# Two-layer transformer forward pass with memory attention and expert routing

A Trainium2 kernel in raw Bass, and a series of changes to it. Each change is traced through the code, then its result is given.

The kernel runs two transformer layers over two tiles of 128 rows: stick-breaking attention with a dense feed-forward in layer 0, differential attention with routed experts in layer 1, and memory attention in both. SP streams weight blocks into six raw slots; the Activation and vector engines split them into `w_hi` and `w_lo` in three slots, and PE multiplies the parts into PSUM. Normalised activations in `nat` are transposed by PE through two spare PSUM banks in a fixed fill order, read as a high part by Activation and as a low part by the vector engine. The pool builds constants and computes inverse roots for the norms. Counting semaphores such as `rstd_ready`, `nat_ready`, `fill_ready`, `spare_taken`, `acc_taken` and `w_used` order the engines, and `link` makes an engine wait for its own previous step.

## The inputs

The reference program's inputs, by name, type and shape:

~~~text
x: float32 [1, 256, 1024]
mem: float32 [1, 256, 1024]
positions: int32 [1, 256]
attn_norm: float32 [2, 1024]
w_in: float32 [2, 1024, 2560]
w_out: float32 [2, 1024, 1024]
mem_norm: float32 [1024]
w_mem_kv: float32 [2, 1024, 512]
mem_q_norm: float32 [2, 64]
mem_k_norm: float32 [2, 64]
diff_q_norm: float32 [1, 64]
diff_k_norm: float32 [1, 64]
diff_lambda: float32 [1, 4, 64]
diff_subln: float32 [1, 128]
ffn_norm: float32 [2, 1024]
dense_w_gate_up: float32 [1, 1024, 5632]
dense_w_down: float32 [1, 2816, 1024]
w_router: float32 [1, 1024, 8]
moe_w_gate_up: float32 [1, 8, 1024, 7168]
moe_w_down: float32 [1, 8, 3584, 1024]
~~~

## The kernel

This version passes the check below. Parts that the changes do not touch are left out, as marked.

~~~python
import math
from contextlib import ExitStack
import numpy as np
import concourse.bass as bass
from concourse import mybir
ALU = mybir.AluOpType
ACT = mybir.ActivationFunctionType
AX = mybir.AxisListType
F32 = mybir.dt.float32
F32R = mybir.dt.float32r
BF16 = mybir.dt.bfloat16
I32 = mybir.dt.int32
P = 128
BANK = 512
RAW_SLOTS = 6
SPLIT_SLOTS = 3
AHEAD = 2
HEAD = 64
ROPE = HEAD // 4
ROPE_THETA = 500000.0
EPS = 1e-6
NEG_BIG = -2.0 ** 100
def build(nc, x_in, mem, positions, attn_norm, w_in, w_out, mem_norm, w_mem_kv, mem_q_norm, mem_k_norm,
          diff_q_norm, diff_k_norm, diff_lambda, diff_subln, ffn_norm, dense_w_gate_up, dense_w_down,
          w_router, moe_w_gate_up, moe_w_down, out):
    _, S, D = x_in.shape
    TILES = S // P
    KD = D // P
    MIX = 3 * D // 4
    WIN = w_in.shape[2]
    FF = dense_w_down.shape[1]
    E = w_router.shape[2]
    FE = moe_w_down.shape[2]
    HALF = BANK // 2
    SCALE = float(HEAD) ** -0.5
    LAM_INIT = 0.8 - 0.6 * math.exp(-0.3 * 1)
    BLOCK = 4 * BANK
    QKW = 2 * MIX
    NSB = MIX // HEAD
    NDIFF = MIX // (2 * HEAD)
    NMEM = (D - MIX) // HEAD
    IN_GROUPS = WIN // BANK
    FF_GROUPS = FF // HALF
    FE_GROUPS = FE // BANK
    assert TILES == 2 and MIX == 768 and WIN == 5 * BANK and FF % HALF == 0 and FE % BANK == 0 and D == 2 * BANK
    BLK_IN, BLK_OUT = [0, 0], [0, 0]
# ... lines 47 to 53 left out
    BLK_MOE = n
    GU_BLOCKS = 4 * FE_GROUPS
    DOWN_BLOCKS = FE // P // 2
    TURN_BLOCKS = GU_BLOCKS + DOWN_BLOCKS
    assert TURN_BLOCKS % RAW_SLOTS == 0 and TURN_BLOCKS % SPLIT_SLOTS == 0
    UNITS = [NSB + NMEM, NDIFF + NMEM]
    LOGIT, REST, FIRST, SECOND, MASK, PLACE1, TMP = range(7)
    MIXED = [BLK_MEM, BLK_OUT[1]]
    PIECES = 4 * (BLK_OUT[0] - BLK_MEM)
    PIECE_AT = {2: [0, 1], 3: [2, 3], **{i: [i] for i in range(4, PIECES)}}
    SPLIT_AT = [3, 7, 11, 15]
    LAG = 2
    STEP_FILLS = [{0: [("qk0", 1), ("memT", 0), ("memT", 1)], 1: [("memT", 2), ("memT", 3)], 2: [("qk0", 2)], 4: [("qk0", 3)],
                   6: [("qk0", 4)], 8: [("qk0", 5)], 10: [("qk0", 6)], 11: [("km", 0)]},
                  {0: [("qk1", 1)], 1: [("qk1", 2)], 2: [("qk1", 3)], 3: [("qk1", 4)], 4: [("qk1", 5), ("km", 1)],
                   6: [("qk1", 6)]}]
    fills = []
    for l in range(2):
        fills += [(f"xT{l}", f) for f in range(4)] + [(f"qk{l}", 0)]
        for s in range(UNITS[l] + LAG):
            fills += STEP_FILLS[l].get(s, []) + ([(f"w{l}", s - LAG)] if s >= LAG else [])
        fills += [(f"oT{l}", f) for f in range(4)] + [(f"fT{l}", f) for f in range(4)]
        fills += [("hT", j) for j in range(FF_GROUPS)] if l == 0 else []
    fills += [("gather", f) for f in range(4)]
    FILL = {name: i for i, name in enumerate(fills)}
    FILL_MOE = len(fills)
    TURN_FILLS = 1 + FE_GROUPS + 4 + 4
    assert TURN_FILLS % 2 == 0
    GATHER_AT = [GU_BLOCKS + 3 + 2 * f for f in range(4)]
    MAX_EXTRA = TILES * S // (P + 1)
    ctx = ExitStack()
    with ctx:
        def sb(name, shape, dt=F32, to=None):
            return (to or ctx).enter_context(nc.sbuf_tensor(name, shape, dt))
        def sem(name):
            return ctx.enter_context(nc.semaphore(name))
# ... lines 90 to 155 left out
        ps = ctx.enter_context(nc.psum_tensor("ps", [P, 8, BANK], F32))
        SPARE = 4
        OUT = 6
# ... lines 159 to 186 left out
        def chain(eng, own):
            done = [0]
            def link(ins):
                done[0] += 1
                ins.then_inc(own, 1)
                eng.wait_ge(own, done[0])
            return link
        def taken(eng, f):
            eng.wait_ge(spare_taken[f % 2], f // 2 + 1)
# ... lines 196 to 202 left out
        ACC = {name: (p, sum(q == p for _, q in groups[:i])) for i, (name, p) in enumerate(groups)}
        def group_taken(eng, name):
            p, uses = ACC[name]
            eng.wait_ge(acc_taken[p], uses + 1)
        ACC_MOE = [sum(q == p for _, q in groups) for p in range(2)]
        ACC_TURN = [(FE_GROUPS + 1) // 2, FE_GROUPS // 2]
        NORMS = {"qm0": 0, "km0": 1, "km1": 2, "q": 3, "k": 4, "qm1": 5, "sub": 6}
        NORM_N = [2 * NMEM] * 3 + [2 * 2 * NDIFF] * 2 + [2 * NMEM, 2 * NDIFF]
        NORM_W = [HEAD] * 6 + [2 * HEAD]
        def score_banks(l, u, half):
            z = ps[:, u % 2 if l == 0 else 2 * (u % 2) + half, :]
            return z[:, 0:P], z[:, P:3 * P]
        def memory_scores(l, u):
            return ps[:, u % 2 * (l + 1), :]
        block = ctx.enter_context(nc.Block())
        def rows(w, k0, kn, c0, cn):
            return w[k0 * P:(k0 + kn) * P, c0:c0 + cn].rearrange("(k p) n -> p k n", p=P)
        def halves(slot):
            v = slot.rearrange("p (k h n) -> p k h n", k=4, h=2)
            return v[:, :, 0, :], v[:, :, 1, :]
# ... lines 223 to 233 left out
        def raw_count(n):
            return 16 * sum(len(dense[m]) for m in range(n % RAW_SLOTS, n + 1, RAW_SLOTS))
        RAW_MOE = [16 * (1 + sum(len(dense[m]) for m in range(s, BLK_MOE, RAW_SLOTS))) for s in range(RAW_SLOTS)]
# ... lines 237 to 244 left out
        def _(sp):
# ... lines 246 to 248 left out
            for b, parts in enumerate(dense):
# ... lines 250 to 252 left out
                for h, src in parts:
                    dst = slot.rearrange("p (k n) -> p k n", n=src.shape[2]) if h is None else halves(slot)[h]
                    sp.dma_start(dst, src).then_inc(raw_landed[b % RAW_SLOTS], 16)
                if b == SPLIT_SLOTS - 1:
                    sp.dma_start(proj[:, :, 0:D], mem.rearrange("b (t p) d -> p (b t) d", p=P)).then_inc(mem_landed, 16)
# ... lines 258 to 288 left out
        def _(pe):
            def spare(f):
                if f >= 2:
                    taken(pe, f - 2)
                return ps[:, SPARE + f % 2, :]
            def product(dst, hi, lo, slot, c0, cn, first, last):
                pe.matmul(dst, hi, w_hi[:, slot, c0:c0 + cn], start=first, stop=False)
                pe.matmul(dst, lo, w_hi[:, slot, c0:c0 + cn], start=False, stop=False)
                return pe.matmul(dst, hi, w_lo[:, slot, c0:c0 + cn], start=False, stop=last)
            def acc_free(name):
                p, uses = ACC[name]
                if uses:
                    pe.wait_ge(acc_taken[p], uses)
                return p
# ... lines 303 to 335 left out
            def fill_nat(name, f):
                bank = spare(FILL[(name, f)])
                t, c0 = f // 2, 4 * (f % 2)
                for j in range(4):
                    mm = pe.transpose(bank[:, j * P:(j + 1) * P], nat[:, t, (c0 + j) * P:(c0 + j + 1) * P], ident[:])
                mm.then_inc(fill_ready, 1)
            def first_block(name, tile_ready, b, tile_block):
                for t in range(TILES):
                    tile_ready(t)
                    fill_nat(name, 2 * t)
                    fill_nat(name, 2 * t + 1)
                    if t == 0:
                        pe.wait_ge(lo_ready, b + 1)
                    taken(pe, FILL[(name, 2 * t)])
                    mm = tile_block(t)
                mm.then_inc(w_used, 1)
            def all_taken(name):
                for f in (2, 3):
                    taken(pe, FILL[(name, f)])
# ... lines 355 to 388 left out
            def attention(l):
# ... lines 390 to 414 left out
                def turn(u):
                    bank = spare(FILL[(f"w{l}", u)])
                    if u < n_mix:
                        pe.wait_ge(att_ready, l * NSB + u + 1)
                    else:
                        pe.wait_ge(z_taken[u % 2], (base + u) // 2 + 1)
                    for j in range(3 if u < n_mix else 4):
                        mm = pe.transpose(bank[:, j * P:(j + 1) * P], att[:, u % 2, j * P:(j + 1) * P], ident[:])
                    mm.then_inc(fill_ready, 1)
                def values(u):
                    taken(pe, FILL[(f"w{l}", u)])
                    if base + u >= 2:
                        pe.wait_ge(head_taken, base + u - 1)
                    n = HEAD * (l + 1) if u < n_mix else HEAD
                    for t in range(TILES):
                        if u < n_mix:
                            parts = [[(0, 0)], [(1, 0), (2, 1)]][t]
                            v = proj[:, :, QKW + n * u:QKW + n * (u + 1)]
                        else:
                            parts = [(2 * t, 0), (2 * t + 1, 1)]
                            v = vm[:, l, :, n * (u - n_mix):n * (u - n_mix + 1)]
                        for j, s in parts:
                            mm = pe.matmul(ps[:, OUT + u % 2, t * n:(t + 1) * n], att_t[:, u % 2, j * P:(j + 1) * P],
                                           v[:, s, :], start=(j == parts[0][0]), stop=(j == parts[-1][0]))
                    mm.then_inc(head_ready, 1)
                step_fill(l, f"qk{l}", 0)
                for s in range(U + LAG + 1):
# ... lines 442 to 445 left out
                    if s < U:
                        scores(s)
                    for i in PIECE_AT.get(s, []) if l == 0 else []:
                        piece(i)
                    if l == 1 and 0 <= s - LAG < U:
                        turn(s - LAG)
                    if s > LAG:
                        values(s - LAG - 1)
            pe.wait_ge(consts_ready, 1)
            for l in range(2):
                acc_free(f"in{l}.0")
                first_block(f"xT{l}", lambda t: pe.wait_ge(nat_ready, [0, 3][l] * TILES + t + 1), BLK_IN[l],
                            lambda t: group_tile(BLK_IN[l], BLK_IN[l], f"in{l}.", t))
                for f in (1, 3):
                    taken(pe, FILL[(f"xT{l}", f)])
                for b in range(BLK_IN[l] + 1, MIXED[l]):
                    group_block(b, BLK_IN[l], f"in{l}.")
                for g in (3, 4):
                    group_taken(pe, f"in{l}.{g}")
                if l == 1:
                    pe.wait_ge(heads_normed, 6)
                attention(l)
                pe.wait_ge(head_taken, sum(UNITS[:l + 1]))
                if l == 1:
                    pe.wait_ge(heads_normed, 8)
                for p in range(2):
                    acc_free(f"out{l}.{p}")
                first_block(f"oT{l}", lambda t: None, BLK_OUT[l],
# ... lines 474 to 527 left out
            def gather(f, bank):
                part = (n_hi, n_lo)[f % 2]
                for j in range(4):
                    k = f // 2 * 4 + j
                    for t in range(TILES):
                        mm = pe.matmul(bank[:, j * P:(j + 1) * P], part[:, t, k * P:(k + 1) * P], pick[:, t, :],
                                       start=(t == 0), stop=(t == TILES - 1))
                mm.then_inc(fill_ready, 1)
            pe.wait_ge(n_ready, 1)
            pe.wait_ge(pick_ready, 1)
            for f in range(4):
                gather(f, spare(FILL[("gather", f)]))
            for f in (0, 1):
                taken(pe, FILL[("gather", f)])
            pe.wait_ge(table_ready, 1)
            turns = pe.value_load(table_i[0:1, 0:1], min_val=E, max_val=E + MAX_EXTRA)
            with pe.Fori(0, turns) as i:
                def turn_taken(f):
                    n = FILL_MOE + f
                    pe.wait_ge(spare_taken[n % 2], i * (TURN_FILLS // 2) + (n // 2 + 1))
                def turn_spare(f):
                    turn_taken(f - 2)
                    return ps[:, SPARE + (FILL_MOE + f) % 2, :]
# ... lines 551 to 604 left out
        def _(act):
            link = chain(act, act_step)
            split_at = [0]
            def split(n, turn=None):
                wait_raw(act, n, turn)
                if turn is None:
                    if n >= SPLIT_SLOTS:
                        act.wait_ge(w_used, n - SPLIT_SLOTS + 1)
                else:
                    act.wait_ge(w_used, turn * TURN_BLOCKS + (n - SPLIT_SLOTS + 1))
                act.copy(w_hi[:, n % SPLIT_SLOTS, :], raw[:, n % RAW_SLOTS, :]).then_inc(hi_ready, 1)
            def split_to(n):
                while split_at[0] < n:
                    split(split_at[0])
                    split_at[0] += 1
            def squares(s, src, t):
                if s + t:
                    act.wait_ge(squares_ready, TILES * s + t)
                act.activation(sil[:].rearrange("p a n -> p (a n)"), src[:, t, :], ACT.Square,
                               accum_out=norm_r[:, s, 0, t:t + 1]).then_inc(squares_ready, 1)
            def take_hi(f, dst, want_used=None):
                act.wait_ge(fill_ready, f + 1)
                act.copy(dst, ps[:, SPARE + f % 2, 0:BANK].rearrange("p (a n) -> p a n", a=dst.shape[1])).then_inc(fill_hi, 1)
            def take_nat(name, f):
                t, c0 = f // 2, 4 * (f % 2)
                take_hi(FILL[(name, f)], t_hi[:, c0:c0 + 4, t * P:(t + 1) * P])
            def split_nat(name):
                for f in range(4):
                    take_nat(name, f)
            def norm_and_split(s, added, name, b):
                for t in range(TILES):
                    group_taken(act, f"{added}{t}")
                    squares(s, x, t)
                    if t == 1:
                        split_to(b + SPLIT_SLOTS)
                    for f in (2 * t, 2 * t + 1):
                        take_nat(name, f)
            act.wait_ge(pool_step, 1)
            act.activation(stat[:, 0, 0, :], minus_half[:, 0:4], ACT.Square)
            for t in range(TILES):
                act.wait_ge(x_landed[t], 16)
                squares(0, x, t)
            def bcast(dst, src):
                act.dma_start(dst, src).then_inc(small_landed, 16)
            for l in range(2):
                bcast(head_gain[:, l, :], mem_k_norm[l].partition_broadcast(P))
                bcast(memq_gain[:, l, :], mem_q_norm[l].partition_broadcast(P))
            bcast(diff_gain[:, 0, :], diff_q_norm[0].partition_broadcast(P))
            bcast(diff_gain[:, 1, :], diff_k_norm[0].partition_broadcast(P))
            bcast(sub_gain[:], diff_subln[0].partition_broadcast(P))
            bcast(lam4[:], diff_lambda[0].partition_broadcast(P))
            with nc.allow_non_contiguous_dma(reason="one position a partition"):
                bcast(pos_i[:], positions.rearrange("b (t p) -> p (b t)", p=P))
            bcast(wr[:], w_router[0].rearrange("(k p) e -> p k e", p=P))
            def unit(l, u):
                n_mix, base, p = UNITS[l] - NMEM, l * UNITS[0], u % 2
                a = att[:, p, :]
                if u >= 2:
                    act.wait_ge(fill_ready, FILL[(f"w{l}", u - 2)] + 1)
                if u < n_mix and l == 0:
                    act.wait_ge(z_ready, base + u + 1)
                    act.activation(a[:, 0:3 * P], ps[:, p, 0:3 * P], ACT.Sigmoid, scale=SCALE)
                    act.activation(a[:, 3 * P:6 * P], ps[:, p, 0:3 * P], ACT.Sigmoid, scale=-SCALE)\
                       .then_inc(z_taken[p], 1)
                elif u < n_mix:
                    act.wait_ge(max_ready, NMEM * l + u + 1)
                    for half in range(2):
                        for t, (c0, c1) in enumerate([(0, P), (P, 3 * P)]):
                            v = a[:, half * 3 * P + c0:half * 3 * P + c1]
                            ins = act.activation(v, score_banks(1, u, half)[t], ACT.Exp, scale=SCALE, bias=stat[:, u % 4, 0, 2 * half + t:2 * half + t + 1],
                                                 accum_out=stat[:, u % 4, 1, 2 * half + t:2 * half + t + 1])
                    ins.then_inc(z_taken[p], 1)
                else:
                    act.wait_ge(max_ready, [u - n_mix, NMEM + u][l] + 1)
                    for t in range(TILES):
                        ins = act.activation(a[:, t * S:(t + 1) * S], memory_scores(l, u)[:, t * S:(t + 1) * S], ACT.Exp,
                                             scale=SCALE, bias=stat[:, u % 4, 0, t:t + 1], accum_out=stat[:, u % 4, 1, t:t + 1])
                    ins.then_inc(z_taken[p], 1)
            def take_weights(l, u):
                f = FILL[(f"w{l}", u)]
                act.wait_ge(fill_ready, f + 1)
                if l * UNITS[0] + u >= 2:
                    act.wait_ge(head_ready, l * UNITS[0] + u - 1)
                n = 3 * P if u < UNITS[l] - NMEM else 4 * P
                act.copy(att_t[:, u % 2, 0:n], ps[:, SPARE + f % 2, 0:n]).then_inc(spare_taken[f % 2], 1)
            def take_step_fills(l, s):
                for name, c in STEP_FILLS[l].get(s, []):
                    f = FILL[(name, c)]
                    if name == "memT":
                        take_nat(name, c)
                    elif name != "km" and c % 2 == 0:
                        act.wait_ge(fill_ready, f + 1)
                        act.copy(qk_t[:, c, :], ps[:, SPARE + f % 2, :]).then_inc(spare_taken[f % 2], 1)
            def take_memory(m):
                act.wait_ge(w_used, BLK_MEM + 2 * m + 2)
                kv = ps[:, 2:4, :]
                act.copy(km[:, m, :, :], kv[:, :, 0:4 * HEAD]).then_inc(km_copied, 1)
                act.copy(vm[:, m, :, :], kv[:, :, 4 * HEAD:8 * HEAD]).then_inc(acc_taken[1], 1)
            for l in range(2):
                if l == 0:
                    split_to(1)
                    for f in range(4):
                        take_nat("xT0", f)
                        if f % 2:
                            split_to(1 + (f + 1) // 2)
                for b in range(BLK_IN[l], MIXED[l]):
                    split_to(b + 1 + AHEAD)
                    g, half = divmod(b - BLK_IN[l], 2)
                    if l == 0 and b == 0:
                        act.wait_ge(mem_landed, 16)
                        for t in range(TILES):
                            squares(1, proj[:, :, 0:D], t)
                        act.wait_ge(nat_ready, 2 * TILES)
                    if l == 0 and b == 4:
                        act.wait_ge(small_landed, 16 * 10)
                        act.copy(wr_split[:, :, 0:E], wr[:]).then_inc(wr_hi_ready, 1)
                        act.wait_ge(lam_sums, 1)
                        act.activation(lam[:, 2:4], lam[:, 0:2], ACT.Exp).then_inc(lam_exp, 1)
                    if l == 0 and b == 6:
                        act.wait_ge(ang_ready, 1)
                        act.activation(ang[:, 4, :, :], ang[:, 2, :, :], ACT.Sin)
                        act.activation(ang[:, 5, :, :], ang[:, 3, :, :], ACT.Sin).then_inc(rope_ready, 1)
                    if half and (l == 1 or g % 2 == 0):
                        p, _ = ACC[f"in{l}.{g}"]
                        act.wait_ge(w_used, b + 1)
                        act.copy(proj[:, :, g * BANK:(g + 1) * BANK], ps[:, 2 * p:2 * p + 2, :]).then_inc(acc_taken[p], 1)
                split_to(MIXED[l] + SPLIT_SLOTS)
                f = FILL[(f"qk{l}", 0)]
                act.wait_ge(fill_ready, f + 1)
                act.copy(qk_t[:, 0, :], ps[:, SPARE + f % 2, :]).then_inc(spare_taken[f % 2], 1)
                for s in range(UNITS[l] + LAG):
                    take_step_fills(l, s)
# ... lines 737 to 759 left out
                        act.activation(sil[:, j % 2, :].rearrange("p (t n) -> p t n", t=2),
                                       ps[:, 2 * p:2 * p + 2, 0:HALF], ACT.Silu).then_inc(sil_ready, 1)
                    j, odd = divmod(bb - 4, 2)
                    if odd == 0 and 0 <= j < FF_GROUPS:
                        take_hi(FILL[("hT", j)], h_hi[:, 2 * j:2 * j + 2, :])
                norm_and_split(3, "fd", "xT1", BLK_IN[1])
            act.copy(n_hi[:], nat[:]).then_inc(n_hi_ready, 1)
            act.activation(stat[:, 0, 0, :], minus_half[:, 0:4], ACT.Exp)
            act.wait_ge(gap_ready, 1)
            act.activation(gap[:, 1, :], gap[:, 0, :], ACT.Exp).then_inc(gap_exp, 1)
            def take_gather(f, k):
                act.copy(g_hi[:, k:k + 4, :], ps[:, SPARE + f % 2, :].rearrange("p (a n) -> p a n", a=4))\
                   .then_inc(spare_taken[f % 2], 1)
            for f in (0, 2):
                F = FILL[("gather", f)]
# ... lines 775 to 778 left out
            with act.Fori(0, turns) as i:
                def filled(f):
                    act.wait_ge(fill_ready, i * TURN_FILLS + (FILL_MOE + f + 1))
# ... lines 782 to 801 left out
                for h in range(2):
                    act.wait_ge(y_scaled, i * 2 + (h + 1))
                    act.copy(y_hi[:, h * BANK:(h + 1) * BANK], sil[:, h, :]).then_inc(y_hi_ready, 1)
                split(BLK_MOE + TURN_BLOCKS - 1 + SPLIT_SLOTS, i)
                act.wait_ge(y_lo_ready, i * 2 + 2)
        @block.vector
        def _(dve):
            link = chain(dve, dve_step)
            split_at = [0]
            def split(n, turn=None):
# ... lines 812 to 815 left out
                dve.tensor_tensor(w_lo[:, n % SPLIT_SLOTS, :], raw[:, n % RAW_SLOTS, :],
                                  w_hi[:, n % SPLIT_SLOTS, :].bitcast(F32), ALU.subtract).then_inc(lo_ready, 1)
            def split_to(n):
                while split_at[0] < n:
                    split(split_at[0])
                    split_at[0] += 1
            def norm(s, src, t):
                if t == 0:
                    dve.wait_ge(gain_landed, 16 * (s + 1))
# ... lines 825 to 827 left out
            his = [0]
            def take_lo(f, dst, hi):
                his[0] += 1
                dve.wait_ge(fill_hi, his[0])
                dve.tensor_tensor(dst, ps[:, SPARE + f % 2, 0:BANK].rearrange("p (a n) -> p a n", a=dst.shape[1]),
                                  hi.bitcast(F32), ALU.subtract).then_inc(spare_taken[f % 2], 1)
            def take_nat(name, f):
                t, c0 = f // 2, 4 * (f % 2)
                take_lo(FILL[(name, f)], t_lo[:, c0:c0 + 4, t * P:(t + 1) * P], t_hi[:, c0:c0 + 4, t * P:(t + 1) * P])
            def split_nat(name):
                for f in range(4):
                    take_nat(name, f)
# ... lines 840 to 848 left out
            def head_sums(name):
                m, src, _ = norm_parts(name)
                if m:
                    dve.wait_ge(sums_ready, m)
                _, A, N, W = src.shape
                sums = head_r[:, m, 0, 0:A * N].rearrange("p (a n) -> p a n", a=A)
                for a in range(A):
                    sq = hid[:].rearrange("p a n -> p (a n)")[:, 0:N * W].rearrange("p (n w) -> p n w", w=W)
                    link(dve.tensor_tensor(sq, src[:, a], src[:, a], ALU.mult))
                    ins = dve.tensor_reduce(sums[:, a, :], sq, AX.X, ALU.add)
                    if a < A - 1:
                        link(ins)
                ins.then_inc(sums_ready, 1)
            def head_apply(name):
                m, src, g = norm_parts(name)
                _, A, N, W = src.shape
                rstd = head_r[:, m, 1, 0:A * N].rearrange("p (a n) -> p a n", a=A)
                dve.wait_ge(head_rstd_ready, m + 1)
                for a in range(A):
                    ins = dve.tensor_tensor(src[:, a], src[:, a], rstd[:, a].unsqueeze(2).to_broadcast([P, N, W]), ALU.mult)
                    if a == A - 1:
                        link(ins)
                for a in range(A):
                    ins = dve.tensor_tensor(src[:, a], src[:, a], g.unsqueeze(1).to_broadcast([P, N, W]), ALU.mult)
                ins.then_inc(heads_normed, 1)
            def norm_and_split(s, added, order, name, b):
                for t in range(TILES):
                    if t == 0:
                        dve.wait_ge(tile0_summed, order + 1)
                    else:
                        dve.wait_ge(w_used, b)
                    dve.tensor_tensor(x[:, t, :], x[:, t, :], ps[:, 2 * t:2 * t + 2, :].rearrange("p a n -> p (a n)"),
                                      ALU.add).then_inc(acc_taken[t], 1)
                    if t == 1:
                        for f in (0, 1):
                            take_nat(name, f)
                    group_taken(dve, f"{added}{t}")
                    norm(s, x, t)
                for f in (2, 3):
                    if b < BLK_MOE:
                        split_to(b + f)
                    take_nat(name, f)
                if b < BLK_MOE:
                    split_to(b + SPLIT_SLOTS)
# ... lines 893 to 897 left out
            def lambda_sums():
                dve.wait_ge(small_landed, 16 * 10)
                link(dve.tensor_tensor(hid[:, 0, 0:HEAD], lam4[:, 0, :], lam4[:, 1, :], ALU.mult))
                link(dve.tensor_tensor(hid[:, 0, HEAD:2 * HEAD], lam4[:, 2, :], lam4[:, 3, :], ALU.mult))
# ... lines 902 to 904 left out
            def lambda_end():
                dve.wait_ge(wr_hi_ready, 1)
                dve.tensor_tensor(wr_split[:, :, E:2 * E], wr[:], wr_split[:, :, 0:E].bitcast(F32), ALU.subtract).then_inc(wr_ready, 1)
                dve.wait_ge(lam_exp, 1)
                link(dve.tensor_tensor(lam[:, 4:5], lam[:, 3:4], lam[:, 2:3], ALU.subtract))
# ... lines 910 to 931 left out
            def unit(l, u):
                n_mix, base, p = UNITS[l] - NMEM, l * UNITS[0], u % 2
                a = att[:, p, :]
                tiles = [(0, P), (P, 3 * P)]
                if u < n_mix and l == 0:
                    dve.wait_ge(z_taken[p], u // 2 + 1)
                    for t, (c0, c1) in enumerate(tiles):
                        kp = a[:, 3 * P + c0:3 * P + c1][:, ::-1]
                        ins = dve.tensor_tensor_scan(keep[:, p, c0 + 2 * t:c1 + 2 * t][:, ::-1], kp, kp, 1.0, ALU.mult, ALU.bypass)
                    link(ins)
                    for t, (c0, c1) in enumerate(tiles):
                        ins = dve.tensor_tensor(a[:, c0:c1], a[:, c0:c1], keep[:, p, c0 + 2 * t + 1:c1 + 2 * t + 1], ALU.mult)
                    ins.then_inc(att_ready, 1)
                elif u < n_mix:
                    dve.wait_ge(z_ready, base + u + 1)
                    mx = stat[:, u % 4, 0, :]
                    z = ps[:, 2 * p:2 * p + 2, :]
                    for t, (c0, c1) in enumerate(tiles):
                        ins = dve.tensor_reduce(mx[:, t:3 + t:2], z[:, :, c0:c1], AX.X, ALU.max)
                    link(ins)
                    ins = dve.tensor_scalar(mx, mx, -SCALE, None, ALU.mult)
                    ins.then_inc(max_ready, 1)
                else:
                    dve.wait_ge(z_ready, base + u + 1)
                    link(dve.tensor_reduce(stat[:, u % 4, 0, 0:TILES], memory_scores(l, u).rearrange("p (t n) -> p t n", t=TILES),
                                           AX.X, ALU.max))
                    dve.tensor_scalar(stat[:, u % 4, 0, 0:TILES], stat[:, u % 4, 0, 0:TILES], -SCALE, None, ALU.mult).then_inc(max_ready, 1)
            def differ(u):
                a, tiles = att[:, u % 2, :], [(0, P), (P, 3 * P)]
                dve.wait_ge(z_taken[u % 2], (UNITS[0] + u) // 2 + 1)
                link(dve.reciprocal(stat[:, u % 4, 2, :], stat[:, u % 4, 1, :]))
                link(dve.tensor_scalar(stat[:, u % 4, 2, 2:4], stat[:, u % 4, 2, 2:4], lam[:, 4:5], None, ALU.mult))
                for t, (c0, c1) in enumerate(tiles):
                    ins = dve.tensor_scalar(a[:, 3 * P + c0:3 * P + c1], a[:, 3 * P + c0:3 * P + c1],
                                            stat[:, u % 4, 2, 2 + t:3 + t], None, ALU.mult)
                link(ins)
                for t, (c0, c1) in enumerate(tiles):
                    ins = dve.scalar_tensor_tensor(out=a[:, c0:c1], in0=a[:, c0:c1], scalar=stat[:, u % 4, 2, t:t + 1],
                                                   in1=a[:, 3 * P + c0:3 * P + c1], op0=ALU.mult, op1=ALU.add)
                ins.then_inc(att_ready, 1)
            def take_head(l, u):
                n_mix = UNITS[l] - NMEM
                o = ps[:, OUT + u % 2, :]
                if u >= n_mix:
                    c0 = MIX + HEAD * (u - n_mix)
                    link(dve.reciprocal(stat[:, u % 4, 2, 0:TILES], stat[:, u % 4, 1, 0:TILES]))
                    dve.wait_ge(head_ready, l * UNITS[0] + u + 1)
                    for t in range(TILES):
                        ins = dve.tensor_scalar(nat[:, t, c0:c0 + HEAD], o[:, t * HEAD:(t + 1) * HEAD],
                                                stat[:, u % 4, 2, t:t + 1], None, ALU.mult)
                else:
                    n = HEAD * (l + 1)
                    dve.wait_ge(head_ready, l * UNITS[0] + u + 1)
                    ins = dve.tensor_copy(nat[:, :, n * u:n * (u + 1)], o[:, 0:2 * n].rearrange("p (t n) -> p t n", t=TILES))
                ins.then_inc(head_taken, 1)
            def take_step_fills(l, s):
                for name, c in STEP_FILLS[l].get(s, []):
                    f = FILL[(name, c)]
                    if name == "memT":
                        take_nat(name, c)
                    elif name == "km" or c % 2:
                        dst = km_t[:, c].rearrange("p c s -> p (c s)") if name == "km" else qk_t[:, c, :]
                        dve.wait_ge(fill_ready, f + 1)
                        dve.tensor_copy(dst, ps[:, SPARE + f % 2, :]).then_inc(spare_taken[f % 2], 1)
            for l in range(2):
                if l == 0:
                    split_to(1)
                    for f in range(4):
                        take_nat("xT0", f)
                        if f % 2:
                            split_to(1 + (f + 1) // 2)
                for b in range(BLK_IN[l], MIXED[l]):
                    split_to(min(b + 1 + AHEAD, MIXED[l]) if l else b + 1 + AHEAD)
                    g, half = divmod(b - BLK_IN[l], 2)
                    if l == 0 and half and g % 2 == 1:
                        p, uses = ACC[f"in{l}.{g}"]
                        dve.wait_ge(w_used, b + 1)
# ... lines 1009 to 1035 left out
                for s in range(UNITS[l] + LAG + 1):
# ... lines 1037 to 1041 left out
                    if s > LAG:
                        take_head(l, s - LAG - 1)
                    if l == 0 and s - 1 in SPLIT_AT:
                        split_to(split_at[0] + 1)
                    if (l, s) in ((0, 4), (1, 1)):
                        group_taken(dve, f"in{l}.{IN_GROUPS - 1}")
                        head_sums(f"qm{l}")
                    if (l, s) in ((0, 5), (1, 3)):
                        head_apply(f"qm{l}")
                    if (l, s) == (0, 8):
                        dve.wait_ge(km_copied, 1)
                        head_sums("km0")
                    if (l, s) == (0, 9):
                        head_apply("km0")
                    if (l, s) == (1, NDIFF + LAG):
                        dve.wait_ge(head_taken, UNITS[0] + NDIFF)
                        head_sums("sub")
                    if (l, s) == (1, NDIFF + LAG + 2):
                        head_apply("sub")
                split_nat(f"oT{l}")
                for b in range(BLK_OUT[l], BLK_OUT[l] + KD // 2):
                    split_to(min(b + 1 + AHEAD, BLK_OUT[l] + KD // 2 + 1))
                norm_and_split([2, 4][l], f"out{l}.", 2 * l, f"fT{l}", BLK_OUT[l] + KD // 2)
                if l == 1:
# ... lines 1066 to 1082 left out
            R = lambda a: route[:, a]
# ... lines 1084 to 1092 left out
            for a in range(2):
# ... lines 1094 to 1099 left out
                if a == 0:
                    link(dve.scalar_tensor_tensor(out=R(REST), in0=R(FIRST), scalar=NEG_BIG, in1=R(LOGIT), op0=ALU.mult, op1=ALU.add))
            dve.tensor_tensor(gap[:, 0, :], gap[:, 3, :], gap[:, 2, :], ALU.subtract).then_inc(gap_ready, 1)
            dve.tensor_tensor(mask_b[:], R(FIRST), R(SECOND), ALU.add).then_inc(mask_ready, 1)
            dve.tensor_tensor(R(MASK), R(FIRST), R(SECOND), ALU.add)
            dve.wait_ge(gap_exp, 1)
# ... lines 1106 to 1116 left out
            def make_pick(col, waited=True):
                dve.tensor_copy(turn_cw[:].unsqueeze(2), turn_w[:, :, col])
                for t in range(TILES):
                    ins = dve.tensor_scalar(pick[:, t, :], slot_row[:], turn_slot[:, t, col], None, ALU.is_equal)
                ins.then_inc(pick_ready, 1)
# ... lines 1122 to 1146 left out
            def take_gather(f, k):
                dve.tensor_copy(g_lo[:, k:k + 4, :], ps[:, SPARE + f % 2, :].rearrange("p (a n) -> p a n", a=4))\
                   .then_inc(spare_taken[f % 2], 1)
            for f in (1, 3):
                F = FILL[("gather", f)]
# ... lines 1152 to 1156 left out
            HI_MOE, SIL_MOE = his[0], FF_GROUPS
            with dve.Fori(0, turns) as i:
                def filled(f):
                    dve.wait_ge(fill_ready, i * TURN_FILLS + (FILL_MOE + f + 1))
                    return FILL_MOE + f
                for b in range(TURN_BLOCKS):
# ... lines 1163 to 1176 left out
                    if rest == 0 and 0 <= j < FE_GROUPS:
                        n = FILL_MOE + 1 + j
                        dve.wait_ge(fill_hi, i * FE_GROUPS + (HI_MOE + j + 1))
                        dve.tensor_tensor(e_lo[:, 4 * j:4 * j + 4, :], ps[:, SPARE + n % 2, :].rearrange("p (a n) -> p a n", a=4),
                                          e_hi[:, 4 * j:4 * j + 4, :].bitcast(F32), ALU.subtract).then_inc(spare_taken[n % 2], 1)
                    if b - 1 in GATHER_AT[1::2]:
                        f = GATHER_AT.index(b - 1)
# ... lines 1184 to 1192 left out
                for h in range(2):
                    dve.wait_ge(y_hi_ready, i * 2 + (h + 1))
                    dve.tensor_tensor(y_lo[:, h * BANK:(h + 1) * BANK], sil[:, h, :], y_hi[:, h * BANK:(h + 1) * BANK].bitcast(F32),
                                      ALU.subtract).then_inc(y_lo_ready, 1)
                for f in range(4):
                    h, t = divmod(f, 2)
# ... lines 1199 to 1201 left out
                    xs = x[:, t, h * BANK:(h + 1) * BANK]
                    dve.tensor_tensor(xs, xs, ps[:, SPARE + n % 2, :], ALU.add).then_inc(spare_taken[n % 2], 1)
        @block.gpsimd
        def _(pool):
            link = chain(pool, pool_step)
            gains = [attn_norm[0], mem_norm, ffn_norm[0], attn_norm[1], ffn_norm[1]]
            def load_gain(s):
                if s:
                    pool.wait_ge(nat_ready, TILES * s)
                pool.dma_start(gain[:], gains[s].partition_broadcast(P)).then_inc(gain_landed, 16)
            def rsqrt(dst, src, width, n):
                link(pool.tensor_scalar(dst, src, 1.0 / width, EPS, ALU.mult, ALU.add))
                return pool.tensor_tensor(dst, dst, minus_half[:, 0:n], ALU.pow)
            def norm_rstd(s):
                if s:
                    load_gain(s)
                for t in range(TILES):
                    pool.wait_ge(squares_ready, TILES * s + t + 1)
                    rsqrt(norm_r[:, s, 2, t:t + 1], norm_r[:, s, 0, t:t + 1], D, 1).then_inc(rstd_ready, 1)
            def head_rstd(name):
                m = NORMS[name]
                pool.wait_ge(sums_ready, m + 1)
                n = NORM_N[m]
                rsqrt(head_r[:, m, 1, 0:n], head_r[:, m, 0, 0:n], NORM_W[m], n).then_inc(head_rstd_ready, 1)
            load_gain(0)
            link(pool.memset(minus_half[:], -0.5))
            link(pool.memset(ident[:], 0.0))
            link(pool.affine_select(out=ident[:], in_=ident[:], compare_op=ALU.not_equal, fill=1.0, base=0,
                                    pattern=[[-1, P]], channel_multiplier=1))
            link(pool.memset(ones[:], 1.0))
            link(pool.affine_select(out=before[:], in_=ones[:], compare_op=ALU.is_ge, fill=0.0, base=-1,
                                    pattern=[[1, P]], channel_multiplier=-1))
            link(pool.memset(hide[:], 0.0))
            for l in range(2):
                link(pool.affine_select(out=hide[:, l, :], in_=hide[:, l, :], compare_op=ALU.is_ge, fill=NEG_BIG, base=l - 1,
                                        pattern=[[-1, P]], channel_multiplier=1))
            link(pool.tensor_copy(hide_b[:], hide[:]))
            link(pool.tensor_copy(ident_b[:], ident[:]))
            link(pool.iota(slot_row[:], pattern=[[1, P]], base=0, channel_multiplier=0, allow_small_or_imprecise_dtypes=True))
            link(pool.iota(down_row[:], pattern=[[1, E]], base=-E, channel_multiplier=0, allow_small_or_imprecise_dtypes=True))
            for j in range(ROPE // 2):
                link(pool.memset(inv_freq[:, :, j], float(np.float32(ROPE_THETA ** (-2 * j / ROPE)))))
            pool.memset(table[:], 0.0).then_inc(consts_ready, 1)
            norm_rstd(0)
            norm_rstd(1)
            pool.wait_ge(small_landed, 16 * 10)
            A = lambda a: ang[:, a]
            two_pi = 2 * math.pi
            parts = [6.28125, float(np.float32(two_pi - 6.28125).astype(np.float16))]
            parts.append(two_pi - sum(parts))
            link(pool.tensor_copy(A(1)[:, :, 0], pos_i[:]))
            link(pool.tensor_tensor(A(0), inv_freq[:], A(1)[:, :, 0:1].to_broadcast([P, TILES, ROPE // 2]), ALU.mult))
            link(pool.tensor_scalar(A(1), A(0), 1.0 / two_pi, None, ALU.mult))
# ... lines 1255 to 1259 left out
            def into_range(v):
                for op, bound, back in ((ALU.is_lt, -math.pi, two_pi), (ALU.is_gt, math.pi, -two_pi)):
                    link(pool.tensor_scalar(A(4), v, bound, back, op, ALU.mult))
                    link(pool.tensor_tensor(v, v, A(4), ALU.add))
                return pool.tensor_scalar(v, v, 3.1415925, -3.1415925, ALU.min, ALU.max)
            link(pool.tensor_copy(A(2), A(0)))
            link(into_range(A(2)))
            link(pool.tensor_scalar(A(3), A(2), math.pi / 2, None, ALU.add))
            into_range(A(3)).then_inc(ang_ready, 1)
            head_rstd("qm0")
            head_rstd("km0")
            norm_rstd(2)
            norm_rstd(3)
            for name in ("km1", "q", "k", "qm1", "sub"):
                head_rstd(name)
            norm_rstd(4)
            pool.wait_ge(n_hi_ready, 1)
            pool.tensor_tensor(n_lo[:], nat[:], n_hi[:].bitcast(F32), ALU.subtract).then_inc(n_ready, 1)
_INS = ["x", "mem", "positions", "attn_norm", "w_in", "w_out", "mem_norm", "w_mem_kv", "mem_q_norm", "mem_k_norm",
        "diff_q_norm", "diff_k_norm", "diff_lambda", "diff_subln", "ffn_norm", "dense_w_gate_up", "dense_w_down",
        "w_router", "moe_w_gate_up", "moe_w_down"]
def kernel(**inputs):
    import concourse.bacc as _bacc
    from concourse.bass_utils import run_bass_kernel_spmd as _run
    nc = _bacc.Bacc("TRN2", target_bir_lowering=False, num_devices=1, dynamic_dma_scratch_size=4096)
    arrays, args = {}, []
    for name in _INS:
        a = np.ascontiguousarray(inputs[name])
        arrays[f"in_{name}"] = a
        args.append(nc.dram_tensor(f"in_{name}", a.shape, mybir.dt.from_np(a.dtype), kind="ExternalInput").ap())
    out = nc.dram_tensor("out_x", inputs["x"].shape, F32, kind="ExternalOutput").ap()
# ... lines 1291 to 1294 left out
~~~

## The check

Each version is built for the chip and then run in the instruction-level simulator with its race detector on. The run must end, and the outputs must be finite and agree with the reference within bounds. A version can fail by a data race (a PSUM bank conflict among them), a semaphore race, a deadlock, NaN or inf, wrong values, a read of memory that it has not written, or a refusal by the build. The simulator fills memory that was never written with NaN and refuses most reads of bytes that still belong to an earlier tile.

## Change 1, to the kernel above

~~~diff
--- before.py
+++ after.py
@@ -451,7 +451,6 @@
                         turn(s - LAG)
                     if s > LAG:
                         values(s - LAG - 1)
-            pe.wait_ge(consts_ready, 1)
             for l in range(2):
                 acc_free(f"in{l}.0")
                 first_block(f"xT{l}", lambda t: pe.wait_ge(nat_ready, [0, 3][l] * TILES + t + 1), BLK_IN[l],
@@ -644,18 +643,6 @@
             for t in range(TILES):
                 act.wait_ge(x_landed[t], 16)
                 squares(0, x, t)
-            def bcast(dst, src):
-                act.dma_start(dst, src).then_inc(small_landed, 16)
-            for l in range(2):
-                bcast(head_gain[:, l, :], mem_k_norm[l].partition_broadcast(P))
-                bcast(memq_gain[:, l, :], mem_q_norm[l].partition_broadcast(P))
-            bcast(diff_gain[:, 0, :], diff_q_norm[0].partition_broadcast(P))
-            bcast(diff_gain[:, 1, :], diff_k_norm[0].partition_broadcast(P))
-            bcast(sub_gain[:], diff_subln[0].partition_broadcast(P))
-            bcast(lam4[:], diff_lambda[0].partition_broadcast(P))
-            with nc.allow_non_contiguous_dma(reason="one position a partition"):
-                bcast(pos_i[:], positions.rearrange("b (t p) -> p (b t)", p=P))
-            bcast(wr[:], w_router[0].rearrange("(k p) e -> p k e", p=P))
             def unit(l, u):
                 n_mix, base, p = UNITS[l] - NMEM, l * UNITS[0], u % 2
                 a = att[:, p, :]
@@ -703,6 +690,18 @@
             for l in range(2):
                 if l == 0:
                     split_to(1)
+                    def bcast(dst, src):
+                        act.dma_start(dst, src).then_inc(small_landed, 16)
+                    for m in range(2):
+                        bcast(head_gain[:, m, :], mem_k_norm[m].partition_broadcast(P))
+                        bcast(memq_gain[:, m, :], mem_q_norm[m].partition_broadcast(P))
+                    bcast(diff_gain[:, 0, :], diff_q_norm[0].partition_broadcast(P))
+                    bcast(diff_gain[:, 1, :], diff_k_norm[0].partition_broadcast(P))
+                    bcast(sub_gain[:], diff_subln[0].partition_broadcast(P))
+                    bcast(lam4[:], diff_lambda[0].partition_broadcast(P))
+                    with nc.allow_non_contiguous_dma(reason="one position a partition"):
+                        bcast(pos_i[:], positions.rearrange("b (t p) -> p (b t)", p=P))
+                    bcast(wr[:], w_router[0].rearrange("(k p) e -> p k e", p=P))
                     for f in range(4):
                         take_nat("xT0", f)
                         if f % 2:
@@ -1228,6 +1227,7 @@
             link(pool.memset(ident[:], 0.0))
             link(pool.affine_select(out=ident[:], in_=ident[:], compare_op=ALU.not_equal, fill=1.0, base=0,
                                     pattern=[[-1, P]], channel_multiplier=1))
+            norm_rstd(0)
             link(pool.memset(ones[:], 1.0))
             link(pool.affine_select(out=before[:], in_=ones[:], compare_op=ALU.is_ge, fill=0.0, base=-1,
                                     pattern=[[1, P]], channel_multiplier=-1))
@@ -1242,7 +1242,6 @@
             for j in range(ROPE // 2):
                 link(pool.memset(inv_freq[:, :, j], float(np.float32(ROPE_THETA ** (-2 * j / ROPE)))))
             pool.memset(table[:], 0.0).then_inc(consts_ready, 1)
-            norm_rstd(0)
             norm_rstd(1)
             pool.wait_ge(small_landed, 16 * 10)
             A = lambda a: ang[:, a]
~~~

The PE wait on `consts_ready` is dropped, the Activation queue issues its small broadcasts after its first weight split, and the pool runs `norm_rstd(0)` right after building `ident`. Two things are to be checked: whether every PE read of `ident`, `hide_b` and `ident_b` is still ordered after the pool's writes, and whether every wait on `small_landed` can be met with the loads issued later.

`ident` is finished by two linked pool steps. `norm_rstd(0)` follows them and raises `rstd_ready`; the vector norms wait on it before raising `nat_ready`, and `first_block` for `xT0`, where PE's first transposes stand, calls `tile_ready(t)`, a `nat_ready` wait, ahead of its `fill_nat` calls. Every transpose through `ident` is therefore behind its last write. `hide_b` and `ident_b` are linked copies that end before the pool raises `ang_ready`. Activation waits on `ang_ready` at block 6 and copies group 4 at block 9, and PE passes `group_taken` for `in0.4` before `attention(0)`, where both are read. That chain orders them.

Each wait on `small_landed` asks for 16 * 10 = 160, and the list holds 4 + 2 + 4 = 10 loads of 16. Ahead of them Activation waits on `pool_step` 1, `x_landed`, its own `squares_ready` and raw block 0; `split(0)` skips `w_used` because 0 < `SPLIT_SLOTS`. None of these needs PE, the vector engine or a pool step behind `small_landed`. Activation's own wait at block 4 stands after the loads, so 160 is always reached.

Verdict: it passes the check.

Result: the version passed the check.

## Change 2, on top of change 1

~~~diff
--- before.py
+++ after.py
@@ -463,6 +463,8 @@
                     group_taken(pe, f"in{l}.{g}")
                 if l == 1:
                     pe.wait_ge(heads_normed, 6)
+                if l == 0:
+                    pe.wait_ge(consts_ready, 1)
                 attention(l)
                 pe.wait_ge(head_taken, sum(UNITS[:l + 1]))
                 if l == 1:
@@ -1242,6 +1244,7 @@
             for j in range(ROPE // 2):
                 link(pool.memset(inv_freq[:, :, j], float(np.float32(ROPE_THETA ** (-2 * j / ROPE)))))
             pool.memset(table[:], 0.0).then_inc(consts_ready, 1)
+            norm_rstd(0)
             norm_rstd(1)
             pool.wait_ge(small_landed, 16 * 10)
             A = lambda a: ang[:, a]
~~~

PE now waits on `consts_ready` before `attention(0)`, and the pool calls `norm_rstd(0)` once more after the `table` memset while the earlier call stays. Two things are to be checked: whether the constants PE reads before that wait are ordered by other semaphores, and whether each wait on `rstd_ready` still counts to the `norm_r` entry that its reader uses.

The pool finishes `ident` in linked steps and then runs the first `norm_rstd(0)`, raising `rstd_ready` to 2. PE's transposes stand behind `nat_ready`, which the vector norms raise after `rstd_ready`, so `ident` is ordered. `hide_b` and `ident_b` are linked before `consts_ready`, awaited ahead of `attention(0)`. The first place holds.

The added call has s = 0, and the `tensor_scalar` in `rsqrt` overwrites `norm_r[:, 0, 2, 0:1]` with mean plus `EPS`. The vector norm of `x` tile 0 was released at `rstd_ready` 1 and multiplies by that entry. The added call waits only on `squares_ready` 1 and 2, already reached, and on `pool_step`. The pool's first wait on vector work, `nat_ready` in `load_gain`, is under `if s`. Nothing orders the overwrite after the read: a data race, and on a chip the norm could take the value without its root.

A second fault follows: increments 3 and 4 of `rstd_ready` come before `norm_rstd(1)` has written its entries. The overwrite precedes those increments, so it is met first.

Verdict: it fails with a data race.

Result: the version failed with a data race.

~~~text
RaceCondition: Single-core race (core 0)
WRITE(norm_r) without proper synchronization with prior op READ(norm_r) which is DVE instruction #4, but this WRITE is only synchronized with DVE instructions through #0.
Prior Instruction I-5245 : DVE TensorScalarPtr wait:S[rstd_ready]>=1 out=[dt.float32@nat_set:[[2048, 128], [1, 1024]]] in=[dt.float32@x_set:[[2048, 128], [1, 1024]], dt.float32@norm_r_set+4:[[30, 128], [1, 1]], dt.float32@gain_set:[[1024, 128], [1, 1024]]] op0=AluOpType.mult reverse0=False op1=AluOpType.mult reverse1=False apply_transpose=False is_tensor_scalar_addr=False is_scalar_tensor_tensor=True is_tensor_tensor_scan=False negate_second_output=False  update:S[nat_ready]++1
[cut]
~~~

## Change 3, on top of change 1

~~~diff
--- before.py
+++ after.py
@@ -463,6 +463,8 @@
                     group_taken(pe, f"in{l}.{g}")
                 if l == 1:
                     pe.wait_ge(heads_normed, 6)
+                if l == 0:
+                    pe.wait_ge(consts_ready, 1)
                 attention(l)
                 pe.wait_ge(head_taken, sum(UNITS[:l + 1]))
                 if l == 1:
@@ -1227,7 +1229,6 @@
             link(pool.memset(ident[:], 0.0))
             link(pool.affine_select(out=ident[:], in_=ident[:], compare_op=ALU.not_equal, fill=1.0, base=0,
                                     pattern=[[-1, P]], channel_multiplier=1))
-            norm_rstd(0)
             link(pool.memset(ones[:], 1.0))
             link(pool.affine_select(out=before[:], in_=ones[:], compare_op=ALU.is_ge, fill=0.0, base=-1,
                                     pattern=[[1, P]], channel_multiplier=-1))
~~~

PE now waits on `consts_ready` before `attention(0)`, and the pool's `norm_rstd(0)` call between the `ident` and `ones` set-up is removed. Two things are to be checked: whether `hide_b` and `ident_b` are complete before PE's attention reads them, and whether `norm_r[:, 0, 2, :]` is written and `rstd_ready` reaches the counts that the vector engine's norms wait for.

The pool links its copies into `hide_b` and `ident_b` before `pool.memset(table[:], 0.0).then_inc(consts_ready, 1)`. Ahead of that increment stand only `load_gain(0)`, which waits on nothing, and the pool's own links. `consts_ready` reaches 1, so both constants would be complete at `attention(0)`.

`rstd_ready` is raised inside `norm_rstd`, and the pool's next call is `norm_rstd(1)`. It starts with `load_gain(1)`, whose `pool.wait_ge(nat_ready, TILES * s)` asks for 2. `nat_ready` rises once per tile from the vector norms, and the norm of `x` tile 0 waits for `rstd_ready` 1. The pool therefore stands at `nat_ready` 0 of 2 and the vector engine at `rstd_ready` 0 of 1, each holding the increment that the other needs. PE stands in `first_block` at `nat_ready` 1 and issues no fill, and Activation stands in `take_nat("xT0", f)` at `fill_ready` 1. The circle is closed.

`norm_r[:, 0, 2, :]` also loses its writer, but its reader is behind the wait that never ends, so the deadlock comes first.

Verdict: it deadlocks.

Result: the version deadlocked.

~~~text
DeadlockException: Deadlock detected!
simulate(): machine quiescent with 36 timeline(s) still parked — deadlock:
  core 0 I-4333: parked on SemWait { wait: SyncWait { sync_type: semaphore, id: 109, ant_name: Some("fill_ready"), wait_mode: sem_ge_imm, wait_value: Some(1), wait_reg: None }, receive_overhead_ns: 8 }
  core 0 I-4335: parked on DeviceAcquire { device: Engine { engine: Activation, component: WAIT_STAGE }, role: OTHER, parts: DeviceParts { mask: 65535, mode: 0 } }
  core 0 I-4337: parked on DeviceAcquire { device: Engine { engine: Activation, component: WAIT_STAGE }, role: OTHER, parts: DeviceParts { mask: 65535, mode: 0 } }
  core 0 I-4339: parked on DeviceAcquire { device: Engine { engine: Activation, component: WAIT_STAGE }, role: OTHER, parts: DeviceParts { mask: 65535, mode: 0 } }
[cut]
~~~
